# A change to a kernel

A Trainium2 kernel in raw Bass. Each change is traced through the code before it is run; then its result is given, and at the end why.

## The inputs

From the reference program:

~~~python
D_MODEL = 1024
BATCH = 1
SEQ = 512
DEPTH = 1
D_CONV = D_MODEL // 2
CONV_WIDTH = 31
M_INNER = D_MODEL // 2
M_HEADS = 4
M_HEAD_DIM = M_INNER // M_HEADS
QK_CONV_WIDTH = 4
CHUNK = 64
N_GROUPS = 4
E_PER_GROUP = 8
N_EXPERTS = N_GROUPS * E_PER_GROUP
TOP_K = 2
D_EXPERT = D_MODEL // 2
EXPERT_ROWS = 128
RMS_EPS = 1e-6
LN_EPS = 1e-5
IN_WIDTHS = (D_CONV, D_CONV, M_INNER, M_INNER, M_INNER, M_INNER, M_HEADS, M_HEADS, D_MODEL, D_MODEL)
D_IN = 2 * D_CONV + 4 * M_INNER + 2 * M_HEADS + 2 * D_MODEL
DEPTH_2 = 2
N_A_LAYERS = DEPTH_2 // 2
N_B_LAYERS = DEPTH_2 - N_A_LAYERS
A_HEADS = 8
A_DK = 128
A_DV = 128
A_CONV = 4
A_CHUNK = 64
A_QK = A_HEADS * A_DK
A_V = A_HEADS * A_DV
A_IN = 2 * A_QK + 2 * A_V + 2 * A_HEADS
B_HEADS = 16
B_KV_HEADS = 4
B_GROUP = B_HEADS // B_KV_HEADS
B_DH = 64
B_WINDOW = 128
B_BLOCK = 128
FFN_DIM = 2816
FFN_CONV = 3
EPS = 1e-6
_drawn_inputs = setup_inputs
def setup_inputs(seed=0):
    out = dict(first_inputs(seed))
    for name, value in second_inputs(seed + 1).items():
        if name != "x":
            out[name + "_2"] = value
    return out
def setup_inputs(seed=0):
    import zlib
    import numpy as np
    out = dict(_drawn_inputs(seed))
    spreads = {}
    factors = {'g_norm1': 6.671,
     'conv_dw_b': 5.256,
     'conv_ln_g': 8.0,
     'conv_ln_b': 6.669,
     'qk_conv_b': 7.338,
     'm_norm_g': 8.0,
     'g_norm2': 3.239,
     'b_rg': 8.0,
     'b_re': 8.0,
     'kv_norm_2': 3.631,
     'kv_b_2': 3.668,
     'b_norm_2': 6.147,
     'b_b_q_2': 8.0,
     'b_b_o_2': 9.834,
     'f_conv_b_2': 2.992,
     'b_sinks_2': 7.7}
    for name, (base, spread) in spreads.items():
        noise = np.random.default_rng([zlib.crc32(name.encode()), seed]).standard_normal(out[name].shape)
        drawn = base * np.exp(spread * noise) if base else spread * noise
        out[name] = __import__('jax').numpy.asarray(drawn.astype(out[name].dtype))
    for name, factor in factors.items():
        out[name] = (out[name] * factor).astype(out[name].dtype)
    return out
~~~

## The kernel

This version passes the check below. Parts that the changes do not touch are left out, as marked.

~~~python
from contextlib import ExitStack
import numpy as np
import concourse.bass as bass
from concourse import mybir
ALU = mybir.AluOpType
ACT = mybir.ActivationFunctionType
AX = mybir.AxisListType.X
F32 = mybir.dt.float32
F32R = mybir.dt.float32r
I32 = mybir.dt.int32
P = 128
D = 1024
T = 512
KD = D // P
NT = T // P
# ... lines 16 to 20 left out
MH = 4
E = 32
NG = 4
EPG = 8
HALF, QUARTER = 64, 32
CAP = HALF + QUARTER
PAIR_ROWS = 2 * HALF + QUARTER
PAIRS = E // 2
# ... lines 29 to 35 stand in the diff
KVH = 4
# ... lines 37 to 49 left out
for _n, _w in ROWS:
# ... lines 51 to 57 stand in the diff
    NCST += _w
# ... lines 59 to 72 left out
TILE_DONE, UNIT_USED, EMPTIED = [], {}, []
# ... lines 74 to 94 left out
GROUPED = (2, 3, 4, 5, 6)
# ... lines 96 to 102 stand in the diff
    f_tok = nc.dram_tensor("h2_tokens", [T, D], F32, kind="Internal").ap()
    y_asg = nc.dram_tensor("y_assignments", [2 * T, D], F32, kind="Internal").ap()
    slots = nc.dram_tensor("slot_table", [SLOT_COLS * P, 2], I32, kind="Internal").ap()
    ctx = ExitStack()
    with ctx:
        def sb(name, shape, dt=F32):
            return ctx.enter_context(nc.sbuf_tensor(name, shape, dt))
        sems = {}
        def S(name):
            if name not in sems:
                sems[name] = ctx.enter_context(nc.semaphore(name))
            return sems[name]
        PS = ctx.enter_context(nc.psum_tensor("PS", [P, 8, 512], F32))
# ... lines 116 to 128 left out
        A = sb("A", [P, 59, 512])
        x = sb("x", [P, KD, T])
        sq = sb("sq", [P, 2, T])
        rstd = sb("rstd", [P, T])
# ... lines 133 to 135 left out
        eps = sb("eps", [P, 4])
        mod = sb("mod", [P, 48])
        gm = sb("gm", [P, 2, KD])
# ... lines 139 to 141 left out
        def C(name):
            w = dict(CONSTS)[name]
            return cst[:, COFF[name]:COFF[name] + w]
        def R(name):
            w = dict(ROWS)[name]
            return row[:, ROFF[name]:ROFF[name] + w]
        ident, ones = C("ident"), C("ones")
        wif = sb("wif", [P, KD, 64])
        bif = sb("bif", [64, 1])
        gr = [A[0:4, u, :] for u in (44, 45, 46, 47, 48, 56, 57, 58)]
# ... lines 152 to 162 stand in the diff
            v = A[:, 48:59, :].rearrange("p a b -> p (a b)")[:, used_r[0]:used_r[0] + n]
            used_r[0] += n
            if len(dims) == 2:
                return v.rearrange("p (a b) -> p a b", b=dims[1])
            if len(dims) == 3:
                return v.rearrange("p (a b c) -> p a b c", b=dims[1], c=dims[2])
            return v
        lg = carve(NT, NG + E)
        rs = [carve(NT) for _ in range(14)]
# ... lines 172 to 182 stand in the diff
        ab = sb("ab", [P, NT, 2 * DH])
        dl = [sb(f"dl{i}", [P, NT, DH]) for i in range(6)]
# ... lines 185 to 213 left out
        o_sum, o_std = [sb(f"o_{n}", [P, NT, DH]) for n in ("sum", "std")]
        l_sum = [A[:, u, :] for u in (24, 25, 26, 27, 28, 29, 54, 55, 56, 57, 58)] + [rstd[:]] + [A[:, u, :] for u in (24, 25, 26, 27)]
        g_last = ab[:, :, 0:DH]
# ... lines 217 to 225 stand in the diff
        def a_r(u, n=1):
# ... lines 227 to 233 stand in the diff
            eng.wait_ge(sem, value)
            eng.sem_inc(S("waits"), 1)
# ... lines 236 to 241 stand in the diff
                e, n = EMPTIED[g]
                eng.wait_ge(S({"A": "ev_act", "D": "ev_dve", "X": "xt"}[e]), n)
# ... lines 244 to 289 left out
        def _(sp):
# ... lines 291 to 324 left out
            def gate_of(q, j, e):
                sp.dma_start(moe_gate[q][j], e[:, 0].rearrange("a p k n -> p (a k) n")).then_inc(S(f"wg{q}{j}"), 16)
            def up_of(j, e):
                sp.dma_start(moe_up[j], e[:, 1].rearrange("a p k n -> p (a k) n")).then_inc(S(f"wu{j}"), 16)
# ... lines 329 to 336 left out
            sp.wait_ge(S("mm"), UNIT_USED["w_out0"])
# ... lines 338 to 353 stand in the diff
                for j in range(2):
                    down_of(j, es[j])
            def gates(q, es):
                for j in range(2):
                    gate_of(q, j, es[j])
            def ups(es):
                for j in range(2):
                    up_of(j, es[j])
# ... lines 362 to 380 stand in the diff
            for j in range(2):
                rwait(sp, S(f"sc{j}"), 32 * n + 16 * NT)
            rwait(sp, S("m_pc"), 2 * PRODUCTS * n)
# ... lines 384 to 404 left out
            sp.wait_ge(S("xt"), 40)
            sp.dma_start(A[:, 12:20, :], att_bias.rearrange("p a b -> p (a b)").rearrange("p (a b) -> p a b", b=512)).then_inc(S("bias"), 16)
            for u in range(UIDX["w_q1"] + 1, UIDX["up1_0"]):
                load(u)
# ... lines 409 to 415 stand in the diff
        def _(pe):
# ... lines 417 to 428 left out
            def norm(n, bank):
                for k in range(KD):
                    pe.wait_ge(S("sq"), sq_count(n) + k + 1)
                    mm(PS[:, bank, :], ones, sq[:, k % 2, :], start=k == 0, stop=k == KD - 1).then_inc(S("sq_used"), 1)
# ... lines 433 to 561 left out
            def out_tile_of(q, u_hi, u_lo):
                slot, ks, cols = out_piece(q)
# ... lines 564 to 577 left out
            pe.wait_ge(S("ml_std"), MH)
            pe.wait_ge(S("h_lo"), 2 * KD)
            for q in range(8, 16):
# ... lines 581 to 587 stand in the diff
                    if p == 0:
                        pe.wait_ge(S("h_lo"), 2 * KD + k + 1)
# ... lines 590 to 629 stand in the diff
                    for j in range(2):
# ... lines 631 to 660 stand in the diff
                    pe.wait_ge(S("m_ht"), 2 * d + (q + 1))
# ... lines 662 to 669 left out
                    last.then_inc(S("m_pc"), 1)
# ... lines 671 to 980 left out
        def _(act):
# ... lines 982 to 986 left out
            def link(ins):
                chain[0] += 1
                ins.then_inc(S("act"), 1)
                act.wait_ge(S("act"), chain[0])
            def inv_sqrt(dst, src, e, scale):
                link(a_(dst, src, ACT.Ln, bias=eps[:, e:e + 1], scale=scale))
                return a_(dst, dst, ACT.Exp, scale=-0.5)
            def norm(n, between=()):
                for k in range(KD):
                    if n == 0:
                        act.wait_ge(S("x_in"), 16)
                    else:
                        act.wait_ge(S("xt"), KD * (n - 1) + k + 1)
                    if k >= 2 and n not in GROUPED:
                        act.wait_ge(S("sq_used"), used_count(n) + k - 1)
                    a_(A[:, k, :] if n in GROUPED else sq[:, k % 2, :], x[:, k, :], ACT.Square).then_inc(S("sq"), 1)
                if n in GROUPED:
                    act.wait_ge(S("sq_used"), used_count(n) + 1)
                    a_(sq[:, 0, :], PS[:, NORM_BANK[n], :], ACT.Copy).then_inc(S("sq"), 1)
                for m in between:
                    w_hi(NU1 + m // 4, m % 4)
                act.wait_ge(S("sq_used"), used_count(n + 1))
                inv_sqrt(token_scale if n == 3 else rstd[:], PS[:, NORM_BANK[n], :], 0, 1.0 / (QUARTER * D if n in GROUPED else D)).then_inc(S("std"), 1)
# ... lines 1010 to 1070 left out
                    act.wait_ge(S("mm"), out_tile(q - 4))
                a_(out_hi(q), ring[:, slot, ks, cols], ACT.Copy).then_inc(S("w_hi"), 1)
            def last_w_hi(p):
                slot = unit_slot(f"w_out{p // 4}")
                act.wait_ge(S(f"unit{slot}"), 16 * (UIDX["w_out0"] // 2 + 1))
                if p >= 2:
                    act.wait_ge(S("mm"), TILE_DONE[G_WOUT + (p - 2) // 4][(p - 2) % 4])
                a_(in_hi(p), ring[:, slot, :, (p % 4) * P:(p % 4 + 1) * P], ACT.Copy).then_inc(S("w_hi"), 1)
            act.wait_ge(S("gT_ev"), 1)
            for hd in range(MH):
# ... lines 1081 to 1083 left out
                for s in range(NT):
                    bias = gT[:, s, hd:hd + 1]
# ... lines 1086 to 1113 left out
            for hd in range(MH):
                a_(A[:, 4 + hd, :], A[:, 4 + hd, :], ACT.Exp, scale=-0.5).then_inc(S("ml_std"), 1)
            for hd in range(MH):
                out_w_hi(8 + hd)
                act.wait_ge(S("hm"), hd + 1)
                a_(hid_r[:, 16 + hd, :], A[:, 8 + hd, :], ACT.Copy).then_inc(S("h_hi"), 1)
            for q in range(12, 16):
                out_w_hi(q)
            for k in range(KD):
                if k in (4, 6):
# ... lines 1124 to 1166 stand in the diff
                    last.then_inc(S("m_y1"), 1)
            def w_hi(u, j, load_count=None, free_count=None, slot=None):
# ... lines 1169 to 1171 left out
                    act.wait_ge(S("mm"), tile_done(u - 1, j) if free_count is None else free_count)
                a_(w_hi_r[:, :, j * P:(j + 1) * P], ring[:, slot, :, j * P:(j + 1) * P], ACT.Copy).then_inc(S("w_hi"), 1)
            def h_hi(ready, count, src=None, dst=None):
                for k in range(KD):
                    act.wait_ge(S(ready), count - KD + k + 1)
# ... lines 1177 to 1412 left out
        def _(dve):
            chain = [0]
            ts, tt, stt, cp = nc.vector.tensor_scalar, nc.vector.tensor_tensor, nc.vector.scalar_tensor_tensor, nc.vector.tensor_copy
            def link(ins):
                chain[0] += 1
                ins.then_inc(S("dve"), 1)
                dve.wait_ge(S("dve"), chain[0])
# ... lines 1420 to 1457 left out
            def norm(n, g, dst, done):
                dve.wait_ge(S("std"), n + 1)
                for k in range(KD):
                    stt(dst[:, k, :], x[:, k, :], g[:, k:k + 1], rstd[:], ALU.mult, ALU.mult).then_inc(S(done), 1)
# ... lines 1462 to 1581 left out
                dve.wait_ge(S("mm"), out_tile(q))
# ... lines 1583 to 1619 left out
            def residual(g, n_of, scale_of=None, bias_of=None, next_unit=NU, tiles=range(4), split_first=True):
                for j in tiles:
# ... lines 1622 to 1631 left out
                        ins = tt(x[:, k, :], src, x[:, k, :], ALU.add)
# ... lines 1633 to 1645 stand in the diff
            def bnum(name, w):
                return C(name).rearrange("p (a b) -> p a b", a=1).broadcast_to([P, NT, w])
            def first_of(dst, vals, mx, num, w, t1):
                link(nc.vector.tensor_reduce(mx, vals, AX, ALU.max))
                link(tt(t1, vals, b3(mx, w), ALU.is_lt))
# ... lines 1651 to 1660 stand in the diff
            def over_g(v):
# ... lines 1662 to 1671 left out
            tt(rs[8], rs[4], rs[3], ALU.subtract).then_inc(S("rg"), 1)
# ... lines 1673 to 1678 stand in the diff
            in_tile, rank = (PS[:, b, 0:NT * E].rearrange("p (a b) -> p a b", b=E) for b in (7, 6))
            link(nc.vector.memset(asg[5][:, 0, :], 0.0))
            link(cp(asg[5][:, 1, :], in_tile[:, 0, :]))
            for t in range(1, NT):
# ... lines 1683 to 1688 stand in the diff
            link(nc.vector.memset(place[:, 0:FIXED, 0], 0.0))
            link(ts(place[:, :, 1], place[:, :, 0], -1.0, 1.0, ALU.mult, ALU.add))
            link(ts(er[6], er[2], -float(QUARTER), float(CAP), ALU.mult, ALU.add))
            link(tt(er[7], er[0], er[6], ALU.subtract))
# ... lines 1693 to 1710 stand in the diff
                cp(posi[:, c, :], rs[9 + c]).then_inc(S("posi"), 1)
            pend = er[4][0:1, :].rearrange("p (a b) -> p a b", a=1).broadcast_to([1, MORE, E])
# ... lines 1713 to 1722 stand in the diff
            link(ts(rs[5], rs[8], 1.0, None, ALU.add))
# ... lines 1724 to 1727 left out
            nc.vector.memset(dl[4][:], 0.0).then_inc(S("m_y1"), 1)
            link(tt(gm[:, 0, :], V("g_final", 0, KD), V("a_norm", 0, KD), ALU.mult))
# ... lines 1730 to 1740 stand in the diff
                slot = u % 2 if slot is None else slot
                dve.wait_ge(S("w_hi"), split_count(u, j) if count is None else count)
                cols = slice(j * P, (j + 1) * P)
                tt(ring_r[:, slot, :, cols], ring[:, slot, :, cols], w_hi_r[:, :, cols].bitcast(F32), ALU.subtract).then_inc(S("w_lo"), 1)
            for j in range(4):
                w_lo(NU1, j)
            dve.wait_ge(S("small2"), 112)
# ... lines 1748 to 2010 left out
            def maxima(u):
# ... lines 2012 to 2017 left out
                bias = A[:, 12 + 2 * g:14 + 2 * g, :].rearrange("p a (b c) -> p (a b) c", c=256)
                if not u // KVH:
                    src, bias = src[:, :, P:256], bias[:, :, P:256]
# ... lines 2021 to 2033 left out
            def block_lo(b):
                cols = slice(b * P, (b + 1) * P)
# ... lines 2036 to 2057 left out
            ffn(1, G_UP1, G_DN1)
# ... lines 2059 to 2108 stand in the diff
                nc.gpsimd.tensor_copy(g_last[:, c, :], row_exp[c % 2][:, :, P - 1])
                pool.wait_ge(S("d_kk"), 2 * c + 2)
                nc.gpsimd.tensor_tensor(q_dec[:, :, cols], q_dec[:, :, cols], row_exp[c % 2], ALU.mult).then_inc(S("d_qk"), 1)
                pool.wait_ge(S("d_dl"), c + 1)
                pool.wait_ge(S("ke"), c + 1)
                nc.gpsimd.tensor_tensor(k_tok[c], k_tok[c], dl[5][:, c, :].rearrange("p (a b) -> p a b", b=1).broadcast_to([P, DH, P]), ALU.mult).then_inc(S("d_qk"), 1)
# ... lines 2115 to 2117 left out
NORM_BANK = [0, 4, 5, 6, 4, 0, 4, 4]
# ... lines 2119 to 2122 left out
def pack(I):
# ... lines 2124 to 2158 left out
    wif = np.zeros((P, KD, 64), np.float32)
# ... lines 2160 to 2171 left out
    vecs = np.concatenate([feat(np.ascontiguousarray(src[n])) for n, _ in VECS], 1)
# ... lines 2173 to 2185 stand in the diff
    dist = p + P - np.arange(2 * P)[None, :]
# ... lines 2187 to 2189 left out
    xt = np.ascontiguousarray(g["x"][0].T.reshape(KD, P, T).transpose(1, 0, 2))
# ... lines 2191 to 2202 left out
~~~

## The check

Each version is built for the chip and then run in the instruction-level simulator with its race detector on. The run must end, and the outputs must be finite and agree with the reference within bounds. A version can fail by a data race, a semaphore race, a deadlock, NaN or inf, wrong values, a read of memory that it has not written, or a refusal by the build. The simulator fills memory that was never written with NaN and refuses most reads of bytes that still belong to an earlier tile.

## Change 1, to the kernel above

~~~diff
--- before.py
+++ after.py
@@ -29,7 +29,8 @@
 FIXED = 2
 MORE = 2 * (2 * T // (CAP + 1 + HALF + 1))
 PAIRS_ALL = PAIRS + MORE
-SLOT_COLS = -(-(PAIRS_ALL + 2) * PAIR_ROWS // P)
+COLS = PAIRS_ALL + 2
+SLOT_COLS = -(-COLS * PAIR_ROWS // P)
 DH = 8
 AH = 16
 HD = 64
@@ -51,7 +52,8 @@
     ROFF[_n] = NROW
     NROW += _w
 CONSTS = [("ident", P), ("ones", P), ("after", P), ("tri_strict", P), ("tri_incl", P),
-          ("iota4", NG), ("iota8", EPG), ("iotab", MORE), ("iotap", E), ("slot0", E), ("slot2", E)]
+          ("iota4", NG), ("iota8", EPG), ("iotab", MORE), ("iotap", E), ("slot0", E), ("slot2", E),
+          ("iotar", CAP), ("nobody", 2), ("mine", NT * 4 * FIXED)]
 COFF, NCST = {}, 0
 for _n, _w in CONSTS:
     COFF[_n] = NCST
@@ -96,7 +98,7 @@
 def sq_count(n):
     return sum(KD + 1 if i in GROUPED else KD for i in range(n))
 def used_count(n):
-    return sum(2 if i in GROUPED else KD for i in range(n))
+    return sum(2 if i in GROUPED else KD if i != 1 else 0 for i in range(n))
 def split_count(u, j):
     return PIECES1 + 4 * (u - NU1) + j + 1
 def build(nc, xt_in, wada, wall, wexp, w_if, w_router, w_ab, vecs, rows, b_if, cst_in, ints, att_bias, out_t):
@@ -152,11 +154,15 @@
         gT = sb("gT", [P, NT, MH])
         wrt = sb("wrt", [P, KD, HALF])
         both = sb("both", [P, NG + E])
+        rbias = sb("rbias", [P, NG + E])
+        wg = wif
+        x2 = [A[:, 40 + k, :] for k in range(KD)]
         tok = sb("tok", [P, 8, 2], I32)
         idx = sb("idx", [P, 2, 2, 2], I32)
         sidx = sb("sidx", [P, 2, 2, 2], I32)
+        places = sb("places", [P, 2, COLS, 2], I32)
         wtok = sb("wtok", [P, 2, NT])
-        blki = sb("blki", [1, 2 * PAIRS_ALL + 1], I32)
+        blki = sb("blki", [1, 2 * PAIRS_ALL + 2], I32)
         used_r = [0]
         def carve(*dims):
             n = int(np.prod(dims))
@@ -172,11 +178,14 @@
         r4 = [carve(NT, NG) for _ in range(3)]
         r8 = [carve(NT, EPG) for _ in range(5)]
         asg = [carve(NT, E) for _ in range(6)]
-        lgT = rstd[:]
+        onehot = [carve(NT, PAIR_ROWS) for _ in range(FIXED)]
+        key = [carve(NT, 2) for _ in range(FIXED)]
+        assert used_r[0] <= 7 * 512
+        sums_q, lgT = sq[:, 0, :], sq[:, 1, :]
+        wshift = sq[:, 0, :].rearrange("p (a b) -> p a b", b=HALF)
         er = [carve(E) for _ in range(8)]
         blk = carve(MORE, E)
-        blkf = carve(MORE + 1)
-        assert used_r[0] <= 11 * 512
+        blkf = carve(MORE + 2)
         posi = sb("posi", [P, 2, NT], I32)
         rstdT = sb("rstdT", [P, NT])
         wab = sb("wab", [P, KD, 2 * DH])
@@ -217,9 +226,9 @@
         token_scale = A[:, 23, :]
         moe_up, moe_dn = [A[:, 0:8], A[:, 32:40]], [A[:, 24:32], h[:]]
         moe_gate = [[A[:, 8:16], A[:, 16:24]], [ring[:, 0], ring[:, 1]]]
-        xg = [A[:, 40:42, :], A[0:QUARTER, 42:44, :]]
+        xg = [[A[:, 40:42, :], A[0:QUARTER, 42:44, :]], [A[:, 55:57, :], A[0:QUARTER, 57:59, :]]]
         x_main, x_rest = A[:, 44:46, :], A[:, 46, 0:KD * QUARTER]
-        hid_main, hid_rest = A[:, 47, :], A[0:HALF, 48, 0:256]
+        hid_main, hid_rest, up_rest = A[:, 47, :], A[0:HALF, 48, 0:256], A[0:HALF, 48, 256:512]
         hT_main, hT_rest = A[:, 49, :], A[:, 50, 0:2 * HALF]
         yb = [A[:, 51:53, :], A[0:QUARTER, 53:55, :]]
         DOUBLES_MIN, DOUBLES_MAX = PAIRS // 2, -(-PAIRS_ALL // 2)
@@ -227,7 +236,7 @@
             for first, size, v in ((0, FT, hid_r), (22, 8, hb_hi_r), (30, 8, w_hi_r), (38, 8, h_hi_r), (46, 13, top_r)):
                 if first <= u and u + n <= first + size:
                     return v[:, u - first:u - first + n, :]
-        PRODUCTS = 5
+        PRODUCTS = 6
         def m_done(i, step):
             return PRODUCTS * i + (step + 1)
         def rwait(eng, sem, value):
@@ -236,6 +245,8 @@
         def doubles(eng):
             eng.wait_ge(S("blocks"), 1)
             return eng.value_load(blki[0:1, 2 * PAIRS_ALL:2 * PAIRS_ALL + 1], min_val=DOUBLES_MIN, max_val=DOUBLES_MAX)
+        def doubles_less_one(eng):
+            return eng.value_load(blki[0:1, 2 * PAIRS_ALL + 1:2 * PAIRS_ALL + 2], min_val=DOUBLES_MIN - 1, max_val=DOUBLES_MAX - 1)
         block = ctx.enter_context(nc.Block())
         def freed(eng, g):
             if g >= 0:
@@ -338,16 +349,15 @@
             gate_of(1, 0, wexp[2:3])
             sp.wait_ge(S("mm"), UNIT_USED["w_out1"])
             down_of(0, wexp[0:1])
-            gate_of(1, 1, wexp[3:4])
             for t in range(NT):
                 sp.wait_ge(S("ht_ev"), t + 1)
                 sp.dma_start(f_tok[t * P:(t + 1) * P, :], A[:, 40 + 2 * t:42 + 2 * t, :].rearrange("p a b -> p (a b)")).then_inc(S("f_tok"), 16)
-            sp.wait_ge(S("logits"), 2)
+            for q in range(2):
+                sp.wait_ge(S(f"xg{q}"), 32)
             down_of(1, wexp[1:2])
-            for j in range(2):
-                sp.wait_ge(S("m_pc"), m_done(0, 2))
-                up_of(j, wexp[2 + j:3 + j])
+            gate_of(1, 1, wexp[3:4])
             n = doubles(sp)
+            m = doubles_less_one(sp)
             def experts(pair):
                 return [wexp[bass.ds(sp.value_load(blki[0:1, bass.ds(2 * pair + j, 1)], min_val=0, max_val=E - 1), 1)] for j in range(2)]
             def downs(es):
@@ -362,19 +372,24 @@
             with sp.Fori(1, n) as d:
                 done = 2 * PRODUCTS * d
                 before, first, second = experts(2 * d - 1), experts(2 * d), experts(2 * d + 1)
+                rwait(sp, S("m_pc"), done + m_done(-2, 1))
                 gates(0, first)
-                rwait(sp, S("m_pc"), done + m_done(-2, 4))
+                rwait(sp, S("m_pc"), done + m_done(-2, 3))
+                ups(before)
+                rwait(sp, S("m_pc"), done + m_done(-2, 5))
                 downs(before)
-                rwait(sp, S("m_pc"), done + m_done(-1, 2))
+                rwait(sp, S("m_pc"), done + m_done(-1, 1))
+                gates(1, second)
+                rwait(sp, S("m_pc"), done + m_done(-1, 3))
                 ups(first)
-                gates(1, second)
-                rwait(sp, S("m_pc"), done + m_done(-1, 4))
+                rwait(sp, S("m_pc"), done + m_done(-1, 5))
                 downs(first)
-                rwait(sp, S("m_pc"), done + m_done(0, 2))
-                ups(second)
-            rwait(sp, S("m_y1"), 2 * n)
-            downs(experts(2 * n - 1))
-            rwait(sp, S("m_sg"), 4 * n)
+            last = experts(2 * m + 1)
+            rwait(sp, S("m_pc"), 2 * PRODUCTS * m + m_done(0, 3))
+            ups(last)
+            rwait(sp, S("m_pc"), 2 * PRODUCTS * m + m_done(0, 5))
+            downs(last)
+            rwait(sp, S("m_sg"), 8 * n)
             sp.dma_start(wab[:], w_ab).then_inc(S("small2"), 16)
             for u in range(NU1, NU1 + 2):
                 sp.dma_start(ring[:, u % 2], wall[u]).then_inc(S(f"unit{u % 2}"), 16)
@@ -409,7 +424,7 @@
             load_up(1)
             for u in range(UIDX["down1_0"], NU):
                 load(u)
-            sp.wait_ge(S("h"), 24)
+            sp.wait_ge(S("h"), 16)
             sp.dma_start(out_t, h[:]).then_inc(S("out"), 16)
             sp.wait_ge(S("out"), 16)
         @block.tensor
@@ -581,7 +596,24 @@
                 if q >= 12:
                     pe.wait_ge(S("ev_dve"), q - 7)
                 out_tile_of(q, lambda k: hid_r[:, 16 + k, :], lambda k: hid_r[:, 8 + k, :])
+            def router_logits(ks):
+                for k in ks:
+                    pe.wait_ge(S("xt"), k + 1)
+                    last = mm(PS[HALF * (k % 2):HALF * (k % 2 + 1), 4, :], wg[:, k, :], x[:, k, :], start=k < 2, stop=k >= KD - 2)
+                return last
+            def square_sums(ks):
+                for k in ks:
+                    g = QUARTER * (k % 4)
+                    pe.wait_ge(S("sq"), sq_count(1) + k + 1)
+                    last = mm(PS[g:g + QUARTER, 5, :], ones[:, 0:QUARTER], x2[k], start=k < 4, stop=k >= 4)
+                return last
             for p in range(KD):
+                if p == KD - 1:
+                    pe.wait_ge(S("wg"), 5)
+                    pe.wait_ge(S("xt"), KD - 2)
+                    mm(PS[:, 7, 0:NG + E], ones, wshift[:, 0, 0:NG + E], start=True, stop=True).then_inc(S("logits"), 1)
+                    router_logits(range(KD - 2))
+                    square_sums(range(4))
                 pe.wait_ge(S("ev_dve"), p + 9)
                 pe.wait_ge(S("w_lo"), PIECES_IN + 16 + p + 1)
                 for k in range(KD):
@@ -590,40 +622,44 @@
                     last = product(PS[:, mix_bank(16 + p), :], (in_hi(p)[:, k, :], ring_r[:, unit_slot(f"w_out{p // 4}"), k, (p % 4) * P:(p % 4 + 1) * P]),
                                    (merged_hi(k), a_r(24 + k)[:, 0, :]), k == 0, k == KD - 1)
                 last.then_inc(S("mm"), 1)
-            norm(1, NORM_BANK[1])
-            freed(pe, 15)
-            for k in range(KD):
-                pe.wait_ge(S("h"), KD + k + 1)
-                last = mm(PS[HALF * (k % 2):HALF * (k % 2 + 1), 1, :], wrt[:, k, :], h[:, k, :], start=k < 2, stop=k >= KD - 2)
+            router_logits(range(KD - 2, KD)).then_inc(S("logits"), 1)
+            square_sums(range(4, KD)).then_inc(S("logits"), 1)
+            pe.wait_ge(S("eps"), 8)
+            pe.wait_ge(S("rexp"), 1)
+            for t in range(NT):
+                last = mm(PS[:, 6, 64 * t:64 * t + NG + E], lgT[:, t * P:(t + 1) * P], both[:], start=True, stop=True)
+            last.then_inc(S("logits"), 1)
+            pe.wait_ge(S("rg"), 1)
+            for t in range(NT):
+                last = mm(PS[:, 7, 64 + t:65 + t], sums_q[:, t * P:(t + 1) * P], ones[:, 0:1], start=True, stop=True)
             last.then_inc(S("logits"), 1)
             def tokens_T(t):
                 if t >= 2:
                     pe.wait_ge(S("ht_ev"), t - 1)
                 for k in range(KD):
-                    last = nc.tensor.transpose(PS[:, 2 + 2 * (t % 2) + k // 4, (k % 4) * P:(k % 4 + 1) * P], h[:, k, t * P:(t + 1) * P], ident)
+                    last = nc.tensor.transpose(PS[:, 2 * (t % 2) + k // 4, (k % 4) * P:(k % 4 + 1) * P], x[:, k, t * P:(t + 1) * P], ident)
                 last.then_inc(S("ht_mm"), 1)
-            tokens_T(0)
-            pe.wait_ge(S("eps"), 8)
-            pe.wait_ge(S("rexp"), 1)
             for t in range(NT):
-                last = mm(PS[:, 0, 64 * t:64 * t + NG + E], lgT[:, t * P:(t + 1) * P], both[:], start=True, stop=True)
-            last.then_inc(S("logits"), 1)
-            for t in range(1, NT):
                 tokens_T(t)
             pe.wait_ge(S("asg"), 1)
             every = asg[2].rearrange("p a b -> p (a b)")
             mm(PS[:, 7, 0:NT * E], ones, every, start=True, stop=True)
             mm(PS[:, 6, 0:NT * E], C("tri_strict"), every, start=True, stop=True).then_inc(S("rank"), 1)
-            n = doubles(pe)
+            for f in range(FIXED):
+                pe.wait_ge(S("rg"), 4 + f)
+                for t in range(NT):
+                    for lo, n, e, bank in ((0, HALF, 0, 5), (HALF, HALF, 1, 5), (P, QUARTER, 0, 4)):
+                        v = 4 * (NT * f + t) + 2 * e
+                        last = mm(PS[lo % P:lo % P + n, bank + 2 * f, 0:2], onehot[f][:, t, lo:lo + n], C("mine")[:, v:v + 2], start=t == 0, stop=t == NT - 1)
+                last.then_inc(S("rank"), 1)
             pe.wait_ge(S("ht_ev"), NT)
-            def rows_T(count):
-                for j in range(2):
-                    pe.wait_ge(S(f"xg{j}"), count)
+            def rows_T(q, count):
+                pe.wait_ge(S(f"xg{q}"), count)
                 for k in range(KD):
-                    last = nc.tensor.transpose(PS[:, k // 4, (k % 4) * P:(k % 4 + 1) * P], xg[0][:, k // 4, (k % 4) * P:(k % 4 + 1) * P], ident)
+                    last = nc.tensor.transpose(PS[:, k // 4, (k % 4) * P:(k % 4 + 1) * P], xg[q][0][:, k // 4, (k % 4) * P:(k % 4 + 1) * P], ident)
                 last.then_inc(S("m_tr"), 1)
                 for k in range(KD):
-                    last = nc.tensor.transpose(PS[:, 2, k * QUARTER:(k + 1) * QUARTER], xg[1][:, k // 4, (k % 4) * P:(k % 4 + 1) * P], ident[0:QUARTER, 0:QUARTER])
+                    last = nc.tensor.transpose(PS[:, 2, k * QUARTER:(k + 1) * QUARTER], xg[q][1][:, k // 4, (k % 4) * P:(k % 4 + 1) * P], ident[0:QUARTER, 0:QUARTER])
                 last.then_inc(S("m_tr"), 1)
             def main_of(bank, w):
                 for k in range(KD):
@@ -631,30 +667,35 @@
                         last = mm(PS[HALF * j:HALF * (j + 1), bank, :], x_main[:, k // 4, (k % 4) * P + HALF * j:(k % 4) * P + HALF * (j + 1)],
                                   w[j][:, k, :], start=k == 0, stop=k == KD - 1)
                 last.then_inc(S("m_pc"), 1)
-            rows_T(16)
+            def rest_of(w):
+                for k in range(KD):
+                    for half in range(2):
+                        g = HALF * (k % 2) + QUARTER * half
+                        last = mm(PS[g:g + QUARTER, 5, 0:256], x_rest[:, k * QUARTER:(k + 1) * QUARTER], w[0][:, k, 256 * half:256 * (half + 1)],
+                                  start=k < 2, stop=k >= KD - 2)
+                last.then_inc(S("m_pc"), 1)
+            rows_T(0, 32)
+            n = doubles(pe)
             with pe.Fori(0, n) as d:
                 for q in range(2):
                     for j in range(2):
                         pe.wait_ge(S(f"wg{q}{j}"), 16 * d + 16)
                     pe.wait_ge(S("m_x"), 4 * d + (2 * q + 1))
                     main_of(3, moe_gate[q])
+                    pe.wait_ge(S("m_x"), 4 * d + (2 * q + 2))
+                    pe.wait_ge(S("m_y1"), 2 * d + (q + 1))
+                    rest_of(moe_gate[q])
                     for j in range(2):
                         pe.wait_ge(S(f"wu{j}"), 32 * d + 16 * (q + 1))
                     main_of(4, moe_up)
-                    pe.wait_ge(S("m_x"), 4 * d + (2 * q + 2))
-                    pe.wait_ge(S("m_y1"), 2 * d + (q + 1))
-                    for k in range(KD):
-                        for t in range(4):
-                            w = (moe_gate[q], moe_up)[t // 2][0]
-                            last = mm(PS[QUARTER * t:QUARTER * (t + 1), 5, 0:256], x_rest[:, k * QUARTER:(k + 1) * QUARTER],
-                                      w[:, k, 256 * (t % 2):256 * (t % 2 + 1)], start=k == 0, stop=k == KD - 1)
-                    last.then_inc(S("m_pc"), 1)
-                    pe.wait_ge(S("m_h"), 4 * d + (2 * q + 1))
+                    pe.wait_ge(S("m_h"), 8 * d + (4 * q + 1))
+                    rest_of(moe_up)
+                    pe.wait_ge(S("m_h"), 8 * d + (4 * q + 2))
                     for k in range(4):
                         last = nc.tensor.transpose(PS[:, 3, k * P:(k + 1) * P], hid_main[:, k * P:(k + 1) * P], ident)
                     last.then_inc(S("m_tr"), 1)
-                    rows_T(32 * d + 16 * (q + 2))
-                    rwait(pe, S("m_h"), 4 * d + (2 * q + 2))
+                    rows_T(1 - q, 32 * d + 32 * (q + 1))
+                    rwait(pe, S("m_h"), 8 * d + (4 * q + 4))
                     for k in range(2):
                         last = nc.tensor.transpose(PS[:, 4, k * HALF:(k + 1) * HALF], hid_rest[:, k * P:(k + 1) * P], ident[0:HALF, 0:HALF])
                     last.then_inc(S("m_tr"), 1)
@@ -1124,43 +1165,55 @@
                     last_w_hi(k // 2 - 2)
                 act.wait_ge(S("merged"), k + 1)
                 a_(merged_hi(k), A[:, 24 + k, :], ACT.Copy).then_inc(S("h_hi"), 1)
-            for p in range(2, 8):
-                last_w_hi(p)
-            norm(1)
             for k in range(KD):
-                act.wait_ge(S("h_pre"), KD + k + 1)
-                a_(h[:, k, :], h[:, k, :], ACT.Identity, bias=mod[:, 24 + k:25 + k]).then_inc(S("h"), 1)
-            act.wait_ge(S("logits"), 1)
-            a_(lgT, PS[:, 1, :], ACT.Copy).then_inc(S("rexp"), 1)
+                if k + 2 < KD:
+                    last_w_hi(k + 2)
+                act.wait_ge(S("xt"), k + 1)
+                a_(x2[k], x[:, k, :], ACT.Square).then_inc(S("sq"), 1)
+            act.wait_ge(S("logits"), 2)
+            a_(lgT, PS[:, 4, :], ACT.Copy).then_inc(S("rexp"), 1)
+            act.wait_ge(S("logits"), 5)
+            inv_sqrt(rstdT[:], PS[:, 7, 64:64 + NT], 0, 1.0 / (QUARTER * D)).then_inc(S("std"), 1)
+            act.wait_ge(S("std"), 2)
             for t in range(NT):
                 act.wait_ge(S("ht_mm"), t + 1)
-                a_(A[:, 40 + 2 * t:42 + 2 * t, :], PS[:, 2 + 2 * (t % 2):4 + 2 * (t % 2), :], ACT.Copy).then_inc(S("ht_ev"), 1)
-            act.wait_ge(S("rg"), 1)
+                a_(A[:, 40 + 2 * t:42 + 2 * t, :], PS[:, 2 * (t % 2):2 + 2 * (t % 2), :], ACT.Identity, scale=rstdT[:, t:t + 1]).then_inc(S("ht_ev"), 1)
+            act.wait_ge(S("rg"), 2)
             a_(r4[0], r4[0], ACT.Exp).then_inc(S("rexp"), 1)
-            act.wait_ge(S("rg"), 2)
+            act.wait_ge(S("rg"), 3)
             a_(rs[8], rs[8], ACT.Exp).then_inc(S("rexp"), 1)
             table(SILU)
-            n = doubles(act)
             def rows_out(count):
                 act.wait_ge(S("m_tr"), count)
-                a_(x_main, PS[:, 0:2, :], ACT.Copy).then_inc(S("m_x"), 1)
+                for k in range(KD):
+                    cols = slice((k % 4) * P, (k % 4 + 1) * P)
+                    last = a_(x_main[:, k // 4, cols], PS[:, k // 4, cols], ACT.Identity, bias=mod[:, 24 + k:25 + k], scale=gm[:, 1, k:k + 1])
+                last.then_inc(S("m_x"), 1)
                 act.wait_ge(S("m_tr"), count + 1)
-                a_(x_rest, PS[:, 2, 0:KD * QUARTER], ACT.Copy).then_inc(S("m_x"), 1)
+                for k in range(KD):
+                    cols = slice(k * QUARTER, (k + 1) * QUARTER)
+                    last = a_(x_rest[:, cols], PS[:, 2, cols], ACT.Identity, bias=mod[:, 24 + k:25 + k], scale=gm[:, 1, k:k + 1])
+                last.then_inc(S("m_x"), 1)
             rows_out(1)
+            n = doubles(act)
             with act.Fori(0, n) as d:
                 for q in range(2):
                     done, turned = 2 * PRODUCTS * d, 8 * d
                     act.wait_ge(S("m_pc"), done + m_done(q, 0))
                     a_(hid_main, PS[:, 3, :], ACT.Silu).then_inc(S("m_sg"), 1)
-                    act.wait_ge(S("m_pc"), done + m_done(q, 2))
-                    a_(hid_rest, PS[0:HALF, 5, 0:256], ACT.Silu).then_inc(S("m_sg"), 1)
+                    act.wait_ge(S("m_pc"), done + m_done(q, 1))
+                    a_(hid_rest, PS[HALF:P, 5, 0:256], ACT.Copy).then_inc(S("m_sg"), 1)
+                    act.wait_ge(S("m_h"), 8 * d + (4 * q + 1))
+                    a_(hid_rest, hid_rest, ACT.Silu).then_inc(S("m_sg"), 1)
+                    act.wait_ge(S("m_pc"), done + m_done(q, 3))
+                    a_(up_rest, PS[HALF:P, 5, 0:256], ACT.Copy).then_inc(S("m_sg"), 1)
                     act.wait_ge(S("m_tr"), turned + (4 * q + 3))
                     a_(hT_main, PS[:, 3, :], ACT.Copy).then_inc(S("m_ht"), 1)
                     rows_out(turned + (4 * q + 4))
-                    act.wait_ge(S("m_pc"), done + m_done(q, 3))
+                    act.wait_ge(S("m_pc"), done + m_done(q, 4))
                     rwait(act, S("sc0"), 32 * d + 16 * (q + NT))
                     a_(yb[0], PS[:, 6:8, :], ACT.Copy).then_inc(S("m_y0"), 1)
-                    act.wait_ge(S("m_pc"), done + m_done(q, 4))
+                    act.wait_ge(S("m_pc"), done + m_done(q, 5))
                     rwait(act, S("sc1"), 32 * d + 16 * (q + NT))
                     for t in range(4):
                         last = a_(yb[1][:, t // 2, 256 * (t % 2):256 * (t % 2 + 1)], PS[QUARTER * t:QUARTER * (t + 1), 5, 256:512], ACT.Copy)
@@ -1633,13 +1686,18 @@
                     ins.then_inc(S("xt"), 1)
                     if not split_first and next_unit < NU:
                         w_lo(next_unit, j)
+            tt(both[:], ident[:, 0:NG + E], ident[:, HALF:HALF + NG + E], ALU.add).then_inc(S("eps"), 1)
             dve.wait_ge(S("x_in"), 32)
             for m in range(2):
                 for j in range(4):
                     if 4 * m + j + 2 < KD:
                         last_w_lo(4 * m + j + 2)
+                    if 4 * m + j == KD - 1:
+                        dve.wait_ge(S("logits"), 1)
+                        link(tt(rbias[:], PS[:, 7, 0:NG + E], R("b_router"), ALU.add))
                     residual(G_WOUT + m, m, tiles=range(j, j + 1), scale_of=lambda k: mod[:, 16 + k:17 + k])
-            norm(1, gm[:, 1, :], h, "h_pre")
+            dve.wait_ge(S("logits"), 3)
+            cp(sums_q, PS[:, 5, :]).then_inc(S("rg"), 1)
             X3 = [P, NT, EPG]
             def b3(v, w):
                 return v.rearrange("p (a b) -> p a b", b=1).broadcast_to([P, NT, w])
@@ -1651,10 +1709,10 @@
                 link(stt(t1, t1, 1000.0, bnum(num, w), ALU.mult, ALU.add))
                 link(nc.vector.tensor_reduce(rs[13], t1, AX, ALU.min))
                 link(tt(dst, bnum(num, w), b3(rs[13], w), ALU.is_equal))
-            tt(both[:], ident[:, 0:NG + E], ident[:, HALF:HALF + NG + E], ALU.add).then_inc(S("eps"), 1)
-            dve.wait_ge(S("logits"), 2)
-            link(tt(lg, PS[:, 0, 0:256].rearrange("p (a b) -> p a b", b=64)[:, :, 0:NG + E],
-                    R("b_router").rearrange("p (a b) -> p a b", a=1).broadcast_to([P, NT, NG + E]), ALU.add))
+            dve.wait_ge(S("logits"), 4)
+            dve.wait_ge(S("std"), 2)
+            link(tt(lg, PS[:, 6, 0:256].rearrange("p (a b) -> p a b", b=64)[:, :, 0:NG + E], b3(rstdT[:], NG + E), ALU.mult))
+            link(tt(lg, lg, rbias[:].rearrange("p (a b) -> p a b", a=1).broadcast_to([P, NT, NG + E]), ALU.add))
             first_of(r4[1], lg[:, :, 0:NG], rs[0], "iota4", NG, r4[2])
             tt(r4[0], lg[:, :, 0:NG], b3(rs[0], NG), ALU.subtract).then_inc(S("rg"), 1)
             X4 = [P, NT, NG, EPG]
@@ -1673,6 +1731,9 @@
             for c in range(2):
                 link(tt(four(asg[c]), over_g(r8[2 + 2 * c]), over_e(r4[1]), ALU.mult))
             tt(asg[2], asg[0], asg[1], ALU.add).then_inc(S("asg"), 1)
+            for f in range(FIXED):
+                mine = C("mine")[:, 4 * NT * f:4 * NT * (f + 1)].rearrange("p (a e c) -> p a e c", e=2, c=2)[:, :, :, 1]
+                link(tt(mine, mine, asg[1][:, :, 2 * f:2 * f + 2], ALU.add))
             def by_expert(v):
                 return v.rearrange("p (a b) -> p a b", a=1).broadcast_to([P, NT, E])
             dve.wait_ge(S("rank"), 1)
@@ -1683,6 +1744,16 @@
                 link(tt(asg[5][:, t + 1, :] if t + 1 < NT else er[0], asg[5][:, t, :], in_tile[:, t, :], ALU.add))
             link(tt(asg[5], asg[5], rank, ALU.add))
             rank = asg[5]
+            dve.wait_ge(S("asg"), 1)
+            X5 = [P, NT, 2, HALF]
+            for f in range(FIXED):
+                link(stt(key[f], rank[:, :, 2 * f:2 * f + 2], 1.0, asg[2][:, :, 2 * f:2 * f + 2], ALU.add, ALU.mult))
+                tt(onehot[f][:, :, 0:P].rearrange("p a (e b) -> p a e b", e=2), C("iotar")[:, 0:HALF].rearrange("p (a e b) -> p a e b", a=1, e=1).broadcast_to(X5),
+                   key[f].rearrange("p a (e b) -> p a e b", b=1).broadcast_to(X5), ALU.is_equal)
+                link(tt(onehot[f][:, :, P:PAIR_ROWS], C("iotar")[:, HALF:CAP].rearrange("p (a b) -> p a b", a=1).broadcast_to([P, NT, QUARTER]),
+                        key[f][:, :, 0:1].broadcast_to([P, NT, QUARTER]), ALU.is_equal))
+                nc.vector.memset(er[3], 1.0).then_inc(S("rg"), 1)
+            dve.wait_ge(S("rg"), 4 + FIXED - 1)
             place = er[2].rearrange("p (a b) -> p a b", b=2)
             count = er[0].rearrange("p (a b) -> p a b", b=2)
             link(tt(place[:, :, 0], count[:, :, 1], count[:, :, 0], ALU.is_gt))
@@ -1693,18 +1764,25 @@
             link(ts(er[1], er[7], 0.0, None, ALU.is_gt))
             for rows_in in range(PAIR_ROWS, T - HALF, PAIR_ROWS):
                 link(stt(er[1], er[7], float(rows_in), er[1], ALU.is_gt, ALU.add))
-            link(nc.vector.memset(er[3], 1.0))
             link(nc.vector.tensor_tensor_scan(er[4], er[3], er[1], 0.0, ALU.mult, ALU.add))
             link(tt(er[5], er[4], er[1], ALU.subtract))
-            link(stt(er[5], er[5], float(PAIR_ROWS), C("slot2"), ALU.mult, ALU.add))
-            link(stt(er[5], er[2], -float(QUARTER), er[5], ALU.mult, ALU.add))
-            link(stt(er[3], er[2], float(HALF), C("slot0"), ALU.mult, ALU.add))
-            link(tt(asg[3], rank, by_expert(er[3]), ALU.add))
-            link(ts(asg[4], rank, float(HALF), float(HALF), ALU.is_ge, ALU.mult))
+            link(tt(er[5], er[5], C("slot2"), ALU.add))
+            for f in range(FIXED):
+                dve.wait_ge(S("rank"), 2 + f)
+                tt(idx[:, f, 0, :], PS[:, 5 + 2 * f, 0:2], C("nobody"), ALU.add).then_inc(S("posi"), 1)
+                tt(idx[0:QUARTER, f, 1, :], PS[0:QUARTER, 4 + 2 * f, 0:2], C("nobody")[0:QUARTER], ALU.add).then_inc(S("posi"), 1)
+            link(stt(er[5], er[2], -float(COLS * QUARTER), er[5], ALU.mult, ALU.add))
+            link(stt(er[3], er[2], float(COLS * HALF), C("slot0"), ALU.mult, ALU.add))
+            link(stt(asg[3], rank, float(COLS), by_expert(er[3]), ALU.mult, ALU.add))
+            link(ts(asg[4], rank, float(HALF), float(COLS * HALF), ALU.is_ge, ALU.mult))
             link(tt(asg[3], asg[3], asg[4], ALU.add))
-            link(tt(asg[4], rank, by_expert(er[6]), ALU.is_ge))
-            link(tt(asg[4], asg[4], by_expert(er[5]), ALU.mult))
+            over = asg[2]
+            link(tt(over, rank, by_expert(er[6]), ALU.subtract))
+            link(stt(asg[4], over, 0.0, by_expert(er[5]), ALU.is_ge, ALU.mult))
             link(tt(asg[3], asg[3], asg[4], ALU.add))
+            for rows_in in range(PAIR_ROWS, T - HALF, PAIR_ROWS):
+                link(ts(asg[4], over, float(rows_in), float(1 - COLS * PAIR_ROWS), ALU.is_ge, ALU.mult))
+                link(tt(asg[3], asg[3], asg[4], ALU.add))
             for c in range(2):
                 link(tt(asg[4], asg[3], asg[c], ALU.mult))
                 link(nc.vector.tensor_reduce(rs[9 + c], asg[4], AX, ALU.add))
@@ -1713,10 +1791,11 @@
             link(tt(blk[0:1], pend, C("iotab")[0:1, :].rearrange("p (a b) -> p a b", b=1).broadcast_to([1, MORE, E]), ALU.is_le))
             link(nc.vector.tensor_reduce(blkf[0:1, 0:MORE], blk[0:1], AX, ALU.add))
             link(ts(blkf[0:1, 0:MORE], blkf[0:1, 0:MORE], float(E - 1), None, ALU.min))
-            link(ts(blkf[0:1, MORE:MORE + 1], er[4][0:1, E - 1:E], 0.5, DOUBLES_MIN + 0.25, ALU.mult, ALU.add))
+            for i in range(2):
+                link(ts(blkf[0:1, MORE + i:MORE + i + 1], er[4][0:1, E - 1:E], 0.5, DOUBLES_MIN + 0.25 - i, ALU.mult, ALU.add))
             link(tt(blki[0:1, 0:E], C("iotap")[0:1, :], er[2][0:1, :], ALU.add))
             link(cp(blki[0:1, E:2 * PAIRS_ALL].rearrange("p (a b) -> p a b", b=2), blkf[0:1, 0:MORE].rearrange("p (a b) -> p a b", b=1).broadcast_to([1, MORE, 2])))
-            cp(blki[0:1, 2 * PAIRS_ALL:2 * PAIRS_ALL + 1], blkf[0:1, MORE:MORE + 1]).then_inc(S("blocks"), 1)
+            cp(blki[0:1, 2 * PAIRS_ALL:2 * PAIRS_ALL + 2], blkf[0:1, MORE:MORE + 2]).then_inc(S("blocks"), 1)
             dve.wait_ge(S("rexp"), 3)
             link(nc.vector.tensor_reduce(rs[1], r4[0], AX, ALU.add))
             link(nc.vector.reciprocal(rs[2], rs[1]))
@@ -1730,11 +1809,14 @@
             n = doubles(dve)
             with dve.Fori(0, n) as d:
                 for q in range(2):
-                    dve.wait_ge(S("m_sg"), 4 * d + (2 * q + 1))
-                    dve.wait_ge(S("m_pc"), 2 * PRODUCTS * d + m_done(q, 1))
+                    dve.wait_ge(S("m_sg"), 8 * d + (4 * q + 2))
+                    tt(hid_rest, hid_rest, PS[0:HALF, 5, 0:256], ALU.add).then_inc(S("m_h"), 1)
+                    dve.wait_ge(S("m_pc"), 2 * PRODUCTS * d + m_done(q, 2))
                     tt(hid_main, hid_main, PS[:, 4, :], ALU.mult).then_inc(S("m_h"), 1)
-                    dve.wait_ge(S("m_sg"), 4 * d + (2 * q + 2))
-                    tt(hid_rest, hid_rest, PS[HALF:P, 5, 0:256], ALU.mult).then_inc(S("m_h"), 1)
+                    dve.wait_ge(S("m_sg"), 8 * d + (4 * q + 4))
+                    tt(up_rest, up_rest, PS[0:HALF, 5, 0:256], ALU.add).then_inc(S("m_h"), 1)
+                    dve.wait_ge(S("m_h"), 8 * d + (4 * q + 3))
+                    tt(hid_rest, hid_rest, up_rest, ALU.mult).then_inc(S("m_h"), 1)
                     dve.wait_ge(S("m_tr"), 8 * d + (4 * q + 6))
                     cp(hT_rest, PS[:, 4, 0:2 * HALF]).then_inc(S("m_hr"), 1)
             def w_lo(u, j, count=None, slot=None):
@@ -2059,50 +2141,61 @@
             norm(7, V("final_norm", 0, KD), h, "h")
         @block.gpsimd
         def _(pool):
+            pool.wait_ge(S("small2"), 96)
+            pool.wait_ge(S("gT_ev"), 1)
+            pool.wait_ge(S("if_mm"), 1)
+            def by_tile(v):
+                return v.rearrange("p (a b) -> p a b", b=1).broadcast_to([P, KD, HALF])
+            nc.gpsimd.tensor_tensor(wshift, wrt[:], by_tile(mod[:, 24:24 + KD]), ALU.mult).then_inc(S("wg"), 1)
+            for i, half in enumerate((4, 2, 1)):
+                pool.wait_ge(S("wg"), i + 1)
+                nc.gpsimd.tensor_tensor(wshift[:, 0:half, :], wshift[:, 0:half, :], wshift[:, half:2 * half, :], ALU.add).then_inc(S("wg"), 1)
+            pool.wait_ge(S("wg"), 4)
+            nc.gpsimd.tensor_tensor(wg[:], wrt[:], by_tile(gm[:, 1, :]), ALU.mult).then_inc(S("wg"), 1)
+            rows_of = (P, QUARTER)
+            def gather(q, j):
+                pool.indirect_dma_start(xg[q][j].rearrange("p a b -> p (a b)"), None, f_tok,
+                                        bass.IndirectOffsetOnAxis(ap=idx[0:rows_of[j], q, j, 0:1], axis=0), bounds_check=T - 1,
+                                        oob_is_err=False).then_inc(S(f"xg{q}"), 16)
+            nc.gpsimd.memset(places[:], 0).then_inc(S("wg"), 1)
+            pool.wait_ge(S("ml_h"), MH)
+            nc.gpsimd.memset(A[:, 56:59, :], 0.0).then_inc(S("wg"), 1)
+            pool.wait_ge(S("wg"), 7)
+            pool.wait_ge(S("f_tok"), 16 * NT)
+            for f in range(FIXED):
+                for j in range(2):
+                    pool.wait_ge(S("posi"), 2 * f + j + 1)
+                    gather(f, j)
             pool.wait_ge(S("slots0"), 16)
-            pool.wait_ge(S("small2"), 96)
-            pool.wait_ge(S("posi"), 2)
-            for t in range(NT):
-                for c in range(2):
+            for c in range(2):
+                pool.wait_ge(S("posi"), 2 * FIXED + c + 1)
+                for t in range(NT):
                     pool.indirect_dma_start(slots, bass.IndirectOffsetOnAxis(ap=posi[:, c, t:t + 1], axis=0),
                                             tok[:, 2 * t + c, :], None).then_inc(S(f"sc{c}"), 16)
-            n = doubles(pool)
             for c in range(2):
                 pool.wait_ge(S(f"sc{c}"), 16 * NT)
-            pool.wait_ge(S("f_tok"), 16 * NT)
-            rows_of = (P, QUARTER)
-            def places(i, q, j):
-                pool.dma_start(idx[0:rows_of[j], q, j, :], slots[bass.ds(PAIR_ROWS * i + P * j, rows_of[j]), :]).then_inc(S(f"idx{j}"), 16)
-            def gather(q, j):
-                pool.indirect_dma_start(xg[j].rearrange("p a b -> p (a b)"), None, f_tok,
-                                        bass.IndirectOffsetOnAxis(ap=idx[0:rows_of[j], q, j, 0:1], axis=0), bounds_check=T - 1,
-                                        oob_is_err=False).then_inc(S(f"xg{j}"), 16)
             for j in range(2):
-                places(0, 0, j)
-            for j in range(2):
-                rwait(pool, S(f"idx{j}"), 16)
-                gather(0, j)
-                places(1, 1, j)
+                pool.dma_start(places[0:rows_of[j], j], slots[COLS * P * j:COLS * (P * j + rows_of[j]), :].rearrange("(p a) b -> p a b", a=COLS)).then_inc(S("places"), 16)
+            n = doubles(pool)
+            pool.wait_ge(S("places"), 32)
             with pool.Fori(0, n) as d:
                 for q in range(2):
+                    rwait(pool, S("m_tr"), 8 * d + (4 * q + 2))
+                    nc.gpsimd.tensor_copy(idx[:, q], places[:, :, bass.ds(2 * d + (q + 2), 1), :].rearrange("p a b c -> p a (b c)")).then_inc(S("sidx"), 1)
+                    rwait(pool, S("sidx"), 4 * d + (2 * q + 1))
                     for j in range(2):
-                        rwait(pool, S(f"idx{j}"), 32 * d + 16 * (q + 2))
-                        rwait(pool, S("m_tr"), 8 * d + (4 * q + j + 1))
-                        gather(1 - q, j)
+                        gather(q, j)
                     for j in range(2):
                         rwait(pool, S(f"sc{j}"), 32 * d + 16 * (q + NT - 1))
-                        nc.gpsimd.tensor_copy(sidx[0:rows_of[j], q, j, :], idx[0:rows_of[j], q, j, :]).then_inc(S("sidx"), 1)
+                    nc.gpsimd.tensor_copy(sidx[:, q], places[:, :, bass.ds(2 * d + q, 1), :].rearrange("p a b c -> p a (b c)")).then_inc(S("sidx"), 1)
                     rwait(pool, S("sidx"), 4 * d + (2 * q + 2))
-                    for j in range(2):
-                        places(2 * d + (q + 2), q, j)
                     for j in range(2):
                         rwait(pool, S(f"m_y{j}"), 2 * d + (q + 2))
                         pool.indirect_dma_start(y_asg, bass.IndirectOffsetOnAxis(ap=sidx[0:rows_of[j], q, j, 1:2], axis=0),
                                                 yb[j].rearrange("p a b -> p (a b)"), None, bounds_check=2 * T - 1,
                                                 oob_is_err=False).then_inc(S(f"sc{j}"), 16)
-            for j in range(2):
-                rwait(pool, S(f"xg{j}"), 32 * n + 16)
-                rwait(pool, S(f"idx{j}"), 32 * n + 32)
+            for q in range(2):
+                rwait(pool, S(f"xg{q}"), 32 * n + 32)
             for c in range(NT):
                 cols = slice(c * P, (c + 1) * P)
                 pool.wait_ge(S("d_eg"), c + 1)
@@ -2173,13 +2266,15 @@
     assert vecs.shape == (P, NVEC)
     rows = np.concatenate([g["b_rg"][0], g["b_re"][0], g["a_dt_bias_2"][0], g["a_A_log_2"][0], g["kv_b_2"][256:], g["b_sinks_2"][0]])
     p, f = np.arange(P)[:, None], np.arange(P)[None, :]
+    t = np.arange(P)[:, None, None] + P * np.arange(NT)[None, :, None] + 0 * np.arange(2)[None, None, :]
+    mine = np.concatenate([np.stack([t - T, 2 * t - 2 * T], -1).reshape(P, -1)] * FIXED, 1)
     zero = np.zeros((P, 1), np.float32)
     e = np.arange(E)
-    slot0 = PAIR_ROWS * (e // 2)
-    slot2 = PAIR_ROWS * PAIRS - CAP - HALF - slot0
+    slot0 = e // 2
+    slot2 = PAIRS - COLS * PAIR_ROWS - slot0
     cst = np.concatenate([np.eye(P), np.ones((P, P)), np.where(f < p, NEG, 0.0), (p < f) * 1.0, (p <= f) * 1.0,
-                          zero + np.arange(NG), zero + np.arange(EPG), zero + np.arange(MORE), zero + 2 * (e // 2), zero + slot0, zero + slot2], 1).astype(np.float32)
-    t = np.arange(P)[:, None, None] + P * np.arange(NT)[None, :, None] + 0 * np.arange(2)[None, None, :]
+                          zero + np.arange(NG), zero + np.arange(EPG), zero + np.arange(MORE), zero + 2 * (e // 2), zero + slot0, zero + slot2,
+                          zero + 1 + np.arange(CAP), zero + np.array([T, 2 * T]), mine], 1).astype(np.float32)
     tokens = np.stack([t, 2 * t + np.arange(2)], -1).reshape(P, -1)
     none = np.tile(np.array([T, 2 * T], np.int64), (P, SLOT_COLS))
     ints = np.concatenate([tokens, none], 1).astype(np.int32)
~~~

### Trace

1. Hunks in order.
- Constants: COLS, with `iotar`, `nobody` and `mine` added. `used_count(1)` contributes 0.
- SBUF: `rbias`, `places`, wg aliasing `wif`, x2 = A40..47. `onehot` and `key` are carved; `sums_q`, `lgT` and `wshift` sit in `sq`.
- xg becomes two buffers (A40..43, A55..58); `up_rest` is added; PRODUCTS = 6.
- SP: loads reordered, `m_sg` target 8n, final `h` target 16.
- PE: router logits on raw x (bank 4), square sums (5), shift (7), one-hot slot products (4–7), `rest_of`.
- ACT: squares into x2, rstdT, affine applied in `rows_out`, four `m_sg` per pair.
- DVE: `rbias`, `sums_q`, one-hots, new slot arithmetic, four `m_h` per pair.
- Pool: weight folding, memsets, early gathers, the `places` table.
- pack: new constants.

2. Sizes. MORE = 2*(1024//162) = 12, PAIRS_ALL = 28, COLS = 30. `-COLS * PAIR_ROWS // P` is -4800//128 = -38, so SLOT_COLS = 38, as before. Printed carve sizes: 144+56+48+160+768+1280+16 = 2472, under 3584 at the assert. Then 256+384+14 gives 3126, still below A55. Growth is about 1.1 KiB; the SBUF total cannot be formed.

3. Is the factored norm equal? Logits are x·(w·gm)·rstd + Σw·mod + b. `wshift` halves 8→4→2→1 on `wg` 1, 2, 3, then the ones matmul broadcasts the sum. Square sums fill four quadrants of 32 equal rows, so the column sum is 32 times the total, matching `1.0 / (QUARTER * D)`. Tokens leave as x*rstdT, and after the transpose the partition is the feature, so scale `gm[:, 1, k:k + 1]` and bias `mod[:, 24 + k...]` fit. Is gm[:,1] rewritten before the loop? The line before the loop writes only `gm[:, 0, :]`.

4. Accumulation bits. `router_logits` starts at k<2 on disjoint halves. `square_sums` starts at k<4 on four quadrants. `rest_of` starts k=0 on quadrants 0,1 and k=1 on 2,3. By the Trainium skill's PSUM page a first matmul clears bank × quadrants written, so none clears another's. The one-hot groups use partitions 0–63 and 64–127 of bank 5.

5. Routing order. `logits`: 1 shift, 2 router, 3 squares, 4 token logits, 5 sums, all from PE. Bank 7 at column 64+t is written after `rg` 1, which follows the linked `rbias` read. `lgT` is written after logits 2 and read after `rexp` 1. DVE takes logits 4 and `std` 2, both reachable. No cycle.

6. Could the last output tiles deadlock? ACT at k=0 issues `last_w_hi(2)` before waiting `xt` 1. DVE tile 5 needs w_hi(7), which ACT issues after `xt` 5. PE at p=7 waits `wg` 5 and `xt` 6; DVE reaches tile 7 and waits logits 1 with six tiles done. It moves.

7. One-hots. key = (rank+1)*member, compared with 1..96. FIXED pairs have place 0, so e0 owns rows 0–63 and 128–159. An unmatched row gives 0 + (T, 2T), outside `bounds_check`. The choice bit comes from asg[1]. Banks 6 and 7 are rewritten for f=1 after `rg` 5, issued after the linked reads of `in_tile` and `rank`. The idx reads release `posi` 1..4, which the gathers await in order. PE touches banks 4 and 5 after xg0 32, and banks 6 and 7 for down products after `rows_T(1, 32)`; both follow those reads.

8. Slot formula, with er2=0 and rank ≥ 96: 30(rank+64)+e//2, plus slot2 = 16−4800−e//2, plus base, gives 30(rank−96)+16+base. With er2=1: 30(rank+128) − 4800 − 960 gives 30(rank−64)+.... Beyond 160 and 320, adding 1−4800 moves on one pair. Reads `(p a)` with a=30 agree; the last index is 2*13+1+2 = 29.

9. Gather counts. xg0 starts at 32 and xg1 at 32. d=0,q=0: `m_tr` 2 frees xg0, its refill gives 64; PE takes rows_T(1, 32). q=1: `m_tr` 6 (rows_T(1) ended at 5), PE takes rows_T(0, 64). d=1,q=0: `m_tr` 10, earlier transposes ended at 9. Waits are full counts, which the DMA page requires. `sidx` runs 1, 2, 3, 4, with the copy-to-gather wait present. Pool's `wg` reaches 7, and is awaited before `places` is loaded or xg1 gathered.

10. Expert steps. `m_sg` 1 main silu, 2 gate copy, 3 silu, 4 up copy; `m_h` 1 gate add, 2 main product, 3 up add, 4 rest product. PE overwrites bank 5 after `m_h` 4q+1, hence after both readers. Silu waits that same value; the last product waits `m_sg` 4q+4. Down products follow `m_h` 4q+4. The next pair's `rest_of` waits `m_y1`. ACT's partition 64–127 source and DVE's 0–63 source are different quadrants, so no collision.

11. Carved memory against `up_rest` (A48, 256:512): its first write needs `m_pc` step 3, and PE passed `m_y1` 1, which DVE gives after the routing arithmetic.

12. SP. At d=1: gates(0) wait m_pc 2, ups of pair 1 wait 4, downs 6, gates(1) 8, ups of pair 2 wait 10, downs 12. The last pair uses m = n−1, so 12m+4 and 12m+6. PE's `wu` 32 for pair 1 is met. `blkf` gives 8.25+c/2 and one less, so both round alike. `h` is overwritten after xg, and norm 1 no longer uses it.

13. What about early writes to x2 (A40..47), to A56..58 after `ml_h`, and to banks 4, 5, 7 at `xt` 6? The definitions of `in_hi`, `merged_hi`, `mix_bank` and the l_sum readers are left out. Old norm 1 already wrote bank 4 from `xt` 1. A skipped gather row in A55 relies on earlier contents; the writer is also unseen. These stay open without a shown failure.

14. Weighing: every printed count, layout and formula agrees. The riskiest new access is the Square into `x2[k]` during the output tiles; its later overwrite by tokens is closed by `act.wait_ge(S("logits"), 5)`, while its earlier tenants are unseen. The forecast is a pass.

Verdict before the run: it passes the check (chance of passing: 72 in 100).

### Result

The version failed with a data race.

~~~text
RaceCondition: Single-core race (core 0)
WRITE(top_r) without proper synchronization with prior op WRITE(A) that updates xg1 to 288, but this WRITE only waited on xg1 >= 256. The prior op is SDMA packets on SWDGE queue 0 (qPoolDynamic) engines 0,1,2,3,4,5,6,7,8,9,10,11,12,13,14,15 (#75 on engine 0).
Prior Instruction I-13668 :  PL DMACopy out=[dt.float32@A_set+29184:[[30208, 32], [1, 1024]]] in=[dt.float32@h2_tokens_set:[[1024, 512], [1, 1024]], dt.int32@idx_set+6:[[8, 32], [1, 1]], R[Pool_val_511_13666]] queue=qPoolDynamic mode=Copy oob_is_err=False cce_op=AluOpType.bypass single_packet=False ant_dge_precooked=False  update:S[xg1]+=16
Current Instruction I-11104 : DVE TensorCopy wait:S[small2]>=112 out=[dt.float32r@top_r_set+6144:[[6656, 128], [1, 128]]] in=[dt.float32@wab_set:[[128, 128], [1, 128]]]  update:S[dve]++1
~~~

## Trying a fix

The DVE copy writes `top_r` at 6144, that is A58, while the gather into `xg[1][1]` (A at 29184, so A57 and A58) is unfinished. That gather brings xg1 to 288; the copy has waited only for 256. With n = 8, Pool's last `gather(1, j)` makes xg1 32n+32 = 288, but PE's last `rows_T(1, ...)` waits for 32n = 256, since this prefetch has no reader. Only Pool's final `rwait` counts it, which holds back no other engine. The new `xg` line set it off, putting the second buffer in A55 to A58. SP must wait for 32n+32 before the `wab` load: its `small2` increment releases the DVE copy, and the ring loads follow too. xg0 needs nothing: PE's last wait on it is already 32n+32.

~~~diff
--- before.py
+++ after.py
@@ -391,4 +391,5 @@
             downs(last)
             rwait(sp, S("m_sg"), 8 * n)
+            rwait(sp, S("xg1"), 32 * n + 32)
             sp.dma_start(wab[:], w_ab).then_inc(S("small2"), 16)
             for u in range(NU1, NU1 + 2):
~~~

The wait counts every increment of xg1, and `small2` 112 carries that order to the DVE copy. It cannot deadlock: the last gather needs `m_tr` 8(n-1)+6 and earlier scatters, none of which depends on SP after its last `downs`. The remaining risk is an engine that reaches A55 to A58 by another path in left-out lines, or a later fault that this race hid. A pass is more likely than not. Chance of passing: 70 in 100.

The patched version passed the check.

The run confirms the patch, though the patched version was not run on a chip. It cures the fault: SP counts the last gather in full before the `wab` load whose increment DVE awaits. It gives up any overlap of that gather with the `wab` and ring loads; a wait in DVE after `small2` would order the reported copy without holding those loads. That no engine reaches A55 to A58 by another path still rests on left-out lines and on the run. "holds back no other engine" is too broad: Pool's later `d_qk` increments follow that wait.

## Why change 1 failed

The deciding rule is the DMA page's: a transfer has landed only when its full count has arrived, so a wait for a lower count does not hold what follows it until the last transfer has landed. Before the change PE's last wait, 32(n-1)+48, was Pool's final count of 32n+16, and DVE's last `m_tr` wait followed it.

On a chip the order is equally absent. Yet column 2n+1 of `places` lies past every used pair, so its indices are likely T, and `bounds_check=T - 1` should drop every row. Likely nothing is written. Harm is unsettled and not run.

The trace in hindsight. Step 9 is true as far as it goes, but it is where the fault was missed. It counted "d=1,q=0: `m_tr` 10" and stopped, never running the last trip or comparing PE's last count with the one in Pool's tail. It judged only whether each buffer was free and full inside the loop.

Step 12 checked SP's loads but not the tail after `m_sg` 8n. The order that the passing kernel had there came through DVE's last `m_tr` wait, for 8n+2. SP's removed `m_y1` wait of 2n did not give it: `m_y1` starts at 1 from DVE's memset, so it reaches 2n one pair before PE's last wait. In the changed kernel the same `m_tr` wait covers xg0 in full but xg1 only up to 32n. The patched version supplies the rest from SP.

Step 13 looked at A56..58 only before the loop, never at their reuse after it, although `top_r` is printed as 13 units from 46. Step 14's "every printed count ... agrees" was therefore false: PE's last count on xg1 is 32n, and Pool's is 32n+32. Two slips elsewhere did not decide the run. In step 1 it is norm 1's term that is 0; `used_count(1)` itself is 8. In step 6 DVE comes to tile 7 with seven tiles behind it, 0 to 6, not six; PE's wait for `xt` 6 is met all the same.

To carry over. When a prefetch loop or its buffers change, compare each buffer's final issued count with the highest count its consumers wait for. A surplus prefetch must be ordered before any reuse of its bytes; a wait for its full count that reaches the reuse directly or through other semaphores does it.
